# A change to a kernel

A Trainium2 kernel in Tile for eight cores. Each change is traced through the code before it is run; then its result is given, and at the end why.

## The inputs

From the reference program:

~~~python
D_MODEL = 2048
BATCH = 1
SEQ = 256
DEPTH = 2
N_META = 16
N_A_LAYERS = DEPTH // 2
N_B_LAYERS = DEPTH - N_A_LAYERS
D_RNN = 5 * D_MODEL // 4
N_GATE_BLOCKS = 16
GATE_BLOCK = D_RNN // N_GATE_BLOCKS
CONV_WIDTH = 4
LRU_C = 8.0
HEAD_DIM = 128
N_DIFF_HEADS = D_MODEL // (2 * HEAD_DIM)
QK_WIDTH = 2 * N_DIFF_HEADS * HEAD_DIM
V_WIDTH = N_DIFF_HEADS * 2 * HEAD_DIM
D_FF = 4 * D_MODEL
ROPE_THETA = 10000.0
Q_BLOCK = 128
NORM_EPS = 1e-6
SUBLN_EPS = 1e-5
kernel_name = "yoco_rglru_diffattn_hybrid"
_drawn_inputs = setup_float32
def setup_float32(seed: int = 0) -> dict:
    key = jax.random.key(0)
    ks = jax.random.split(key, 24)
    f32 = jnp.float32
    def nrm(k, shape, fan_in):
        return jax.random.normal(k, shape, f32) * (fan_in ** -0.5)
    def gain(k, shape):
        return 1.0 + 0.05 * jax.random.normal(k, shape, f32)
    u = jax.random.uniform(ks[10], (N_A_LAYERS, D_RNN), f32, minval=0.9, maxval=0.999)
    a0 = u ** (1.0 / LRU_C)
    a_lambda = jnp.log(a0) - jnp.log1p(-a0)
    return {
        "x": jax.random.normal(ks[0], (BATCH, SEQ, D_MODEL), f32),
        "meta_tokens": jax.random.normal(ks[1], (N_META, D_MODEL), f32),
        "a_norm_g": gain(ks[2], (N_A_LAYERS, D_MODEL)),
        "a_w_in": nrm(ks[3], (N_A_LAYERS, D_MODEL, 2 * D_RNN), D_MODEL),
        "a_conv_w": nrm(ks[4], (N_A_LAYERS, CONV_WIDTH, D_RNN), CONV_WIDTH),
        "a_conv_b": 0.02 * jax.random.normal(ks[5], (N_A_LAYERS, D_RNN), f32),
        "a_w_r": nrm(ks[6], (N_A_LAYERS, N_GATE_BLOCKS, GATE_BLOCK, GATE_BLOCK), GATE_BLOCK),
        "a_b_r": 0.02 * jax.random.normal(ks[7], (N_A_LAYERS, D_RNN), f32),
        "a_w_i": nrm(ks[8], (N_A_LAYERS, N_GATE_BLOCKS, GATE_BLOCK, GATE_BLOCK), GATE_BLOCK),
        "a_b_i": 0.02 * jax.random.normal(ks[9], (N_A_LAYERS, D_RNN), f32),
        "a_lambda": a_lambda,
        "a_w_out": nrm(ks[11], (N_A_LAYERS, D_RNN, D_MODEL), D_RNN),
        "kv_norm_g": gain(ks[12], (D_MODEL,)),
        "w_kv": nrm(ks[13], (D_MODEL, QK_WIDTH + V_WIDTH), D_MODEL),
        "b_norm_g": gain(ks[14], (N_B_LAYERS, D_MODEL)),
        "b_w_q": nrm(ks[15], (N_B_LAYERS, D_MODEL, QK_WIDTH), D_MODEL),
        "b_lambda": 0.1 * jax.random.normal(ks[16], (N_B_LAYERS, 4, HEAD_DIM), f32),
        "b_subln_g": gain(ks[17], (N_B_LAYERS, 2 * HEAD_DIM)),
        "b_w_o": nrm(ks[18], (N_B_LAYERS, V_WIDTH, D_MODEL), V_WIDTH),
        "mlp_norm_g": gain(ks[19], (DEPTH, D_MODEL)),
        "mlp_w1": nrm(ks[20], (DEPTH, D_MODEL, D_FF), D_MODEL),
        "mlp_w2": nrm(ks[21], (DEPTH, D_FF, D_MODEL), D_FF),
        "final_norm_g": gain(ks[22], (D_MODEL,)),
    }
def setup_float32(seed=0):
    import zlib
    import numpy as np
    out = dict(_drawn_inputs(seed))
    spreads = {}
    factors = {'a_b_r': 8.0, 'a_b_i': 8.0, 'kv_norm_g': 2.716, 'b_norm_g': 6.325, 'b_subln_g': 3.041}
    for name, (base, spread) in spreads.items():
        noise = np.random.default_rng([zlib.crc32(name.encode()), seed]).standard_normal(out[name].shape)
        drawn = base * np.exp(spread * noise) if base else spread * noise
        out[name] = __import__('jax').numpy.asarray(drawn.astype(out[name].dtype))
    for name, factor in factors.items():
        out[name] = (out[name] * factor).astype(out[name].dtype)
    return out
def setup_inputs():
    return {k: jnp.asarray(v).astype(jnp.bfloat16) for k, v in setup_float32(0).items()}
~~~

## The kernel

This version passes the check below. Parts that the changes do not touch are left out, as marked.

~~~python
import math
import numpy as np
import concourse.bass as bass
from concourse import mybir
SH = ("core_a", "core_b", "hbm")
BF = mybir.dt.bfloat16
FH = mybir.dt.float16
F32 = mybir.dt.float32
ALU = mybir.AluOpType
ACT = mybir.ActivationFunctionType
AX = mybir.AxisListType
NF = 8
# ... lines 13 to 15 left out
D = 2048
L = 272
META = 16
KT = 16
HALVES = ((0, 144), (144, 128))
TT = (((0, 16), (16, 128)), ((0, 128),))
QOFF = (16, 0)
EPS = 1e-6
# ... lines 24 to 29 stand in the diff
        "a_conv_w": (None, None, SH),
        "a_conv_b": (None, SH),
        "a_w_r": (None, SH, None, None),
        "a_b_r": (None, SH),
        "a_w_i": (None, SH, None, None),
        "a_b_i": (None, SH),
        "a_lambda": (None, SH),
        "a_w_out": (None, None, SH),
# ... lines 38 to 50 left out
def kernel(tc, ins, outs):
    nc = tc.nc
    pe, act, dve, pool_e, sp = nc.tensor, nc.scalar, nc.vector, nc.gpsimd, nc.sync
    x = ins["x"]
    rope_dram = nc.inline_tensor(_tables(), name="rope_tab")
    pid = sp.partition_id()
    with (
        tc.sbuf_pool(name="wp", bufs=1) as wp,
        tc.sbuf_pool(name="cp", bufs=1) as cp,
        tc.sbuf_pool(name="xp", bufs=1) as xp,
        tc.sbuf_pool(name="tp", bufs=2) as tp,
        tc.psum_pool(name="ps", bufs=8) as pp,
        tc.manual_schedule(),
    ):
        def bank(name="bank"):
            return pp.tile([128, 512], F32, name=name, tag="bank")
        def bankb(name="bankb", dt=BF):
            return pp.tile([128, 1024], dt, name=name, tag="bank")
        warm = cp.tile([128, 128], BF, name="warm")
        dve.memset(warm[:], 0.0)
        ident = cp.tile([128, 128], BF, name="ident")
        identf = cp.tile([128, 128], F32, name="identf")
        identh = cp.tile([128, 128], FH, name="identh")
        pool_e.memset(identf[:], 0.0)
        pool_e.affine_select(
            out=identf[:], in_=identf[:], compare_op=ALU.not_equal, fill=1.0,
            base=0, pattern=[[-1, 128]], channel_multiplier=1,
        )
        dve.tensor_copy(ident[:], identf[:])
        dve.tensor_copy(identh[:], identf[:])
        xm = xp.tile([16, D], BF, name="xm", tag="big3")
        xa = xp.tile([128, D], BF, name="xa", tag="big0")
        xb = xp.tile([128, D], BF, name="xb", tag="big1")
        xo = xp.tile([128, 3, 256], BF, name="xo")
        gl = cp.tile([54, 128], BF, name="gl")
        vl = cp.tile([8, 320], BF, name="vl")
        sp.dma_start(out=xa[:, 0:1024], in_=x[0, 0:128, 0:1024])
        act.dma_start(out=xm[:], in_=ins["meta_tokens"][:, :])
        act.dma_start(out=gl[0:16, :], in_=ins["a_norm_g"][0, :].rearrange("(k p) -> k p", p=128))
        sp.dma_start(out=xa[:, 1024:2048], in_=x[0, 0:128, 1024:2048])
# ... lines 91 to 93 left out
        wrn = wp.tile([128, KT, 320], BF, name="wrn", tag="WA")
        wga = wp.tile([128, KT, 320], BF, name="wga", tag="WB")
        for c in range(4):
            sp.dma_start(out=wrn[:, 4 * c:4 * c + 4, :], in_=ins["a_w_in"][0, c * 512:(c + 1) * 512, bass.ds(pid * 320 + 2560, 320)].rearrange("(k p) f -> p k f", p=128))
        gw = [cp.tile([128, 2, 320], BF, name=f"gw{i}") for i in range(3)]
        for t in (gw[1], gw[2], gw[0]):
            pool_e.memset(t[:], 0.0)
        for n, (w, b) in enumerate((("a_w_r", "a_b_r"), ("a_w_i", "a_b_i"))):
            pool_e.dma_start(out=gw[1][0:32, n, 0:160], in_=ins[w][0, 0, 128:160, :])
            pool_e.dma_start(out=gw[2][0:1, n, :], in_=ins[b][:, :])
        sp.dma_start(out=xb[:], in_=x[0, 128:256, :])
        for n, w in enumerate(("a_w_r", "a_w_i")):
            sp.dma_start(out=gw[0][:, n, 0:160], in_=ins[w][0, 0, 0:128, :])
            sp.dma_start(out=gw[1][32:128, n, 160:320], in_=ins[w][0, 1, 0:96, :])
            sp.dma_start(out=gw[2][64:128, n, 160:320], in_=ins[w][0, 1, 96:160, :])
        for c in range(4):
            sp.dma_start(out=wga[:, 4 * c:4 * c + 4, :], in_=ins["a_w_in"][0, c * 512:(c + 1) * 512, bass.ds(pid * 320, 320)].rearrange("(k p) f -> p k f", p=128))
        sp.dma_start(out=gl[16:32, :], in_=ins["kv_norm_g"][:].rearrange("(k p) -> k p", p=128))
        sp.dma_start(out=gl[32:48, :], in_=ins["b_norm_g"][0, :].rearrange("(k p) -> k p", p=128))
        sp.dma_start(out=gl[48:52, :], in_=ins["mlp_norm_g"][:, :].rearrange("l (j p) -> (l j) p", p=128))
        sp.dma_start(out=gl[52:54, :], in_=ins["b_subln_g"][0, :].rearrange("(j p) -> j p", p=128))
        sp.dma_start(out=xo[0:16, 0, :], in_=ins["meta_tokens"][:, bass.ds(pid * 256, 256)])
        sp.dma_start(out=xo[:, 1, :], in_=x[0, 0:128, bass.ds(pid * 256, 256)])
        sp.dma_start(out=xo[:, 2, :], in_=x[0, 128:256, bass.ds(pid * 256, 256)])
        wraw = wp.tile([128, 8192], BF, name="wraw")
        w2raw = wp.tile([128, 8192], BF, name="w2raw")
# ... lines 120 to 122 left out
        queue, gate, depth = [], [], [3]
        def wload(out, in_):
            d = sp.dma_start(out=out, in_=in_)
            if len(queue) >= depth[0]:
                tc.add_manual_dep(d.ins, queue[-depth[0]].ins.name, mybir.DependencyInfo(mybir.DependencyClass.Sync, mybir.DependencyReason.DATA), reason="bound the loads in flight")
            if gate:
                tc.add_manual_dep(d.ins, gate.pop().ins.name, mybir.DependencyInfo(mybir.DependencyClass.Sync, mybir.DependencyReason.DATA), reason="leave the DMA queues to the exchange")
# ... lines 130 to 132 left out
        def load_w1(l, cs):
            for c in cs:
                t = wp.tile([128, 8, 256], BF, name=f"w1_{l}_{c}", tag=f"w1_{c}")
                mp, kh = c // 2, c % 2
                wload(t[:], ins["mlp_w1"][l, kh * 1024:(kh + 1) * 1024, mp * 256:(mp + 1) * 256].rearrange("(k p) f -> p k f", p=128))
                W1[l, c] = t
        def load_w2(l, cs):
            for c in cs:
                if l == 0:
                    if c < 4:
                        t = w2raw[:, c * 2048:(c + 1) * 2048].rearrange("p (k f) -> p k f", k=8)
                    else:
                        t = wp.tile([128, 8, 256], BF, name=f"w2_{l}_{c}", tag=f"w2_{c}")
                    src = ins["mlp_w2"][0, bass.ds(pid * 1024, 1024), c * 256:(c + 1) * 256]
                else:
                    if c < 4:
                        t = wp.tile([128, 8, 256], BF, name=f"w2_{l}_{c}", tag=f"w2_{c + 4}")
                    else:
                        t = w2late[(c - 4) // 2][:, c % 2]
                    src = ins["mlp_w2"][1, c * 1024:(c + 1) * 1024, bass.ds(pid * 256, 256)]
                wload(t[:], src.rearrange("(k p) f -> p k f", p=128))
                W2[l, c] = t
        w2late = []
        rope = cp.tile([128, 2, L], FH, name="rope")
        lamb = cp.tile([128, 4, 128], BF, name="lamb")
        gfin = cp.tile([128, 256], BF, name="gfin")
        def load_misc():
            sp.dma_start(out=rope[:], in_=rope_dram[:, :, :])
            sp.dma_start(out=lamb[:], in_=ins["b_lambda"][0:1].to_broadcast([128, 4, 128]))
            sp.dma_start(out=gfin[:], in_=ins["final_norm_g"][:].unsqueeze(0).to_broadcast([128, 256]))
        def load_attn():
            wk = wp.tile([128, KT, 256], BF, name="wk", tag="WA")
            wq = wp.tile([128, KT, 256], BF, name="wq", tag="WB")
# ... lines 166 to 181 left out
        ones = cp.tile([128, 8], BF, name="ones")
        dve.memset(ones[:], 1.0)
        mask = cp.tile([128, 128], BF, name="mask")
        pool_e.memset(mask[:], 0.0)
        pool_e.affine_select(out=mask[:], in_=mask[:], compare_op=ALU.is_ge, fill=-1e30, base=0,
                             pattern=[[-1, 128]], channel_multiplier=1)
        rotT = cp.tile([128, 128], FH, name="rotT")
        pool_e.memset(rotT[:], 0.0)
        pool_e.affine_select(out=rotT[:], in_=rotT[:], compare_op=ALU.not_equal, fill=-1.0, base=-64,
                             pattern=[[-1, 128]], channel_multiplier=1)
        pool_e.affine_select(out=rotT[:], in_=rotT[:], compare_op=ALU.not_equal, fill=1.0, base=64,
                             pattern=[[-1, 128]], channel_multiplier=1)
        nhalf = cp.tile([128, 8], F32, name="nhalf")
        dve.memset(nhalf[:], -0.5)
# ... lines 196 to 198 left out
        diag = cp.tile([128, 3, 4, 128], BF, name="diag")
        rsm = [cp.tile([128, 2], F32, name=f"rsx{g}") for g in range(2)]
        ssx = [cp.tile([128, 2], F32, name=f"ssx{g}") for g in range(2)]
        rbx = [cp.tile([128, T], F32, name=f"rbx{g}") for g, (_, T) in enumerate(HALVES)]
        nlam = cp.tile([128, 1], F32, name="nlam")
        xT = [xp.tile([128, KT, T], BF, name=f"xT{g}", tag=f"xT{g}") for g, (_, T) in enumerate(HALVES)]
        xpre = xp.tile([128, 3, 3 + L], FH, name="xpre")
        hs = xp.tile([128, 3, L], F32, name="hs")
        for g in range(2):
            dve.memset(ssx[g][:], 0.0)
        dve.memset(prm[:], 0.0)
        dve.memset(xpre[:, :, 0:3], 0.0)
        pool_e.memset(hs[:], 0.0)
        ybuf = [xp.tile([128, 8, 2, T], FH, name=f"ybuf{g}") for g, (_, T) in enumerate(HALVES)]
        rbuf = ybuf
        y2buf = [xp.tile([128, 8, T], FH, name=f"y2buf{g}") for g, (_, T) in enumerate(HALVES)]
        hraw = [xp.tile([128, 8 * 2 * 144], BF, name=f"hraw{g}") for g in range(2)]
        hbuf = [hraw[g][:, 0:16 * T].rearrange("p (j r t) -> p j r t", r=8, j=2) for g, (_, T) in enumerate(HALVES)]
        sbuf_ = [[xp.tile([128, 8, 2], F32, name=f"sb{e}_{g}") for g in range(2)] for e in range(4)]
        everything = [t[:] for t in (*ybuf, *y2buf, *hraw, *sbuf_[0], *sbuf_[1], *sbuf_[2], *sbuf_[3], wraw, w2raw)]
        with tc.collective(replica_groups=G8, shared_outs=everything, sems=38) as cc:
# ... lines 220 to 222 left out
            wload(wo2[64:128, :, :], aw[256:320])
            def bcast(dst, src, pat, kind="repeat"):
                s = cc.sems[sem_i[0]]
                sem_i[0] += 1
                inc = cc.remote_dma_broadcast_einops(dst, src, remote_sem=s, **{kind: pat})
                cc.wait_inc(s, inc, acquire=[dst])
            def ftile(shape, name):
# ... lines 230 to 239 stand in the diff
                    m = pe.matmul(b[:, t0:t0 + n], rs[0:n, c:c + 1].to_broadcast([n, 128]), identf[0:n, 0:n], start=True, stop=True)
                dve.tensor_copy(dst, b[:, 0:dst.shape[1]])
                return m
            red = [None]
            def recv_stats(g, e, ncol):
# ... lines 245 to 251 stand in the diff
                row_bcast(rb[:], rs, tts)
                return rb
            def stats(g, e, tts):
                rs = recv_stats(g, e, len(tts))
                return rs, stats_row(g, rs, tts)
            def xt_pe(src, k4s):
                res = []
                for k4 in k4s:
                    b = bankb()
                    bv = b[:, 0:512].rearrange("p (k t) -> p k t", k=4)
                    for k in range(4):
                        kk = 4 * k4 + k
                        pe.transpose(bv[:, k, :], src[:, kk * 128:(kk + 1) * 128], ident[:])
                    res.append((k4, bv))
                return res
            def xt_ev(g, k4, bv, on_act):
                dst = xT[0][:, :, 16:144] if g == 0 else xT[1][:]
                if not on_act:
                    dve.tensor_tensor(out=dst[:, 4 * k4:4 * k4 + 4, :], in0=bv,
                                      in1=gT[:, 4 * k4:4 * k4 + 4].unsqueeze(2).to_broadcast([128, 4, 128]), op=ALU.mult)
                else:
                    for k in range(4):
                        kk = 4 * k4 + k
                        act.activation(dst[:, kk, :], bv[:, k, :], ACT.Copy, scale=gT[:, kk:kk + 1])
# ... lines 276 to 280 left out
            def bank3(g):
                T = HALVES[g][1]
                return bank()[:, 0:3 * T].rearrange("p (u t) -> p u t", u=3)
            def rb3(g):
                return rbx[g][:].unsqueeze(1).to_broadcast([128, 3, HALVES[g][1]])
            def xpre_ev(g, bs):
                t0, T = HALVES[g]
                if isinstance(bs, list):
                    for u in range(3):
                        dve.tensor_tensor(out=xpre[:, u, 3 + t0:3 + t0 + T], in0=bs[u][:, u, :], in1=rbx[g][:], op=ALU.mult)
                else:
                    dve.tensor_tensor(out=xpre[:, :, 3 + t0:3 + t0 + T], in0=bs, in1=rb3(g), op=ALU.mult)
            def conv(g):
                t0, T = HALVES[g]
                cb = bank()
# ... lines 296 to 300 left out
                dve.tensor_tensor(out=xr[:], in0=cbv, in1=prm[:, :, 4:5].to_broadcast([128, 3, T]), op=ALU.add)
                dve.memset(xr[0:1, 2, :], 1.0)
                return xr
            def gates(g, xr):
                T = HALVES[g][1]
                ths = []
                for n in range(2):
                    bv = bank3(g)
                    for u, ks in enumerate(((0, 1, 2), (0, 1, 2), (1, 2))):
# ... lines 310 to 312 left out
                    act.activation(th[:], bv, ACT.Tanh, scale=0.5)
                    ths.append(th)
                return ths
            def decay(g, th):
                T = HALVES[g][1]
                s = ftile([128, 3, T], "s")
                dve.scalar_tensor_tensor(out=s[:], in0=th[:], scalar=1.0, in1=sp4[:].unsqueeze(2).to_broadcast([128, 3, T]), op0=ALU.add, op1=ALU.mult)
                a = ftile([128, 3, T], "a")
                act.activation(a[:], s[:], ACT.Exp, scale=-1.0)
# ... lines 322 to 324 left out
                act.activation(a2[:], a[:], ACT.Square)
                return a, a2, tq
            def inp(ix, xr):
                dve.scalar_tensor_tensor(out=ix[:], in0=ix[:], scalar=1.0, in1=xr[:], op0=ALU.add, op1=ALU.mult)
            def root(a2, tq):
                dve.scalar_tensor_tensor(out=a2[:], in0=a2[:], scalar=1.0, in1=tq[:], op0=ALU.add, op1=ALU.mult)
                act.activation(a2[:], a2[:], ACT.Sqrt, scale=1.0 / 16.0)
            def inp2(ix, q):
                dve.tensor_tensor(out=ix[:], in0=ix[:], in1=q[:], op=ALU.mult)
            def gate_ev(g, bs):
                gx = htile([128, 3, HALVES[g][1]], "gx")
                dve.tensor_tensor(out=gx[:], in0=bs, in1=rb3(g), op=ALU.mult)
                return gx
            def gelu_poly(g, gx):
                u2 = htile([128, 3, HALVES[g][1]], "u2")
                dve.tensor_tensor(out=u2[:], in0=gx[:], in1=gx[:], op=ALU.mult)
                dve.tensor_scalar(out=u2[:], in0=u2[:], scalar1=0.044715, scalar2=1.0, op0=ALU.mult, op1=ALU.add)
                dve.tensor_tensor(out=u2[:], in0=u2[:], in1=gx[:], op=ALU.mult)
                return u2
            def gelu_tanh(u2):
                act.activation(u2[:], u2[:], ACT.Tanh, scale=GC0)
            def lru_scan(g, a, ix, us):
                t0, T = HALVES[g]
                for u in us:
                    init = 0.0 if g == 0 else hs[:, u, t0 - 1:t0]
                    dve.tensor_tensor_scan(out=hs[:, u, t0:t0 + T], data0=a[:, u, :], data1=ix[:, u, :], initial=init, op0=ALU.mult, op1=ALU.add)
            def lru_out(g, gx, u2, part):
# ... lines 352 to 355 left out
                dve.scalar_tensor_tensor(out=gg[:], in0=u2[:, us, :], scalar=1.0, in1=gx[:, us, :], op0=ALU.add, op1=ALU.mult)
                y = htile([128, n, T], "y")
                dve.tensor_tensor(out=y[:], in0=hs[:, us, t0:t0 + T], in1=gg[:], op=ALU.mult)
# ... lines 359 to 362 left out
            xoT = xp.tile([128, 2, L], BF, name="xoT")
            h = [xp.tile([128, 2, T], F32, name=f"h{g}") for g, (_, T) in enumerate(HALVES)]
            h2b = [xp.tile([128, 2, T], F32, name=f"h2_{g}") for g, (_, T) in enumerate(HALVES)]
            h3 = [xp.tile([128, 2, 128], F32, name=f"h3_{g}") for g in range(2)]
            xo_ps = [None]
            def own_residual():
                b = bankb()
                bv = b[:, 0:2 * L].rearrange("p (j t) -> p j t", j=2)
                for j in range(2):
                    cs = slice(j * 128, (j + 1) * 128)
                    pe.transpose(bv[:, j, 16:144], xo[:, 1, cs], ident[:])
                    pe.transpose(bv[:, j, 144:272], xo[:, 2, cs], ident[:])
                for j in range(2):
                    pe.transpose(bv[:, j, 0:16], xo[0:16, 0, j * 128:(j + 1) * 128], ident[0:16, 0:16])
                xo_ps[0] = bv
            def send_hj(hv, dst, gcol, j):
                n = hv.shape[2]
                hb = htile([128, n], "hb", BF)
                sc = 1.0 if gcol is None else gT[:, gcol + j:gcol + j + 1]
                if j == 0:
                    act.activation(hb[:], hv[:, j, :], ACT.Copy, scale=sc)
                elif gcol is None:
                    dve.tensor_copy(hb[:], hv[:, j, :])
                else:
                    dve.tensor_scalar(out=hb[:], in0=hv[:, j, :], scalar1=sc, scalar2=None, op0=ALU.mult)
                bcast(dst[:, j], hb[:], "R p t -> S p R t")
# ... lines 389 to 395 stand in the diff
                b = bank()
                for c, (c0, m) in enumerate(tts):
                    for j in range(2):
                        pe.matmul(b[0:m, c:c + 1], sq[:, j, c0:c0 + m], ones[:, 0:1], start=j == 0, stop=j == 1)
                ss = tp.tile([128, 2], F32, name="ss", tag=f"ss{g}", bufs=1)
                dve.memset(ss[:], 0.0)
                for c, (c0, m) in enumerate(tts):
                    dve.tensor_copy(ss[0:m, c:c + 1], b[0:m, c:c + 1])
                bcast(sbuf_[e][g][:], ss[:], "R p c -> S p R c")
            def wout(g, mid=None):
                t0, T = HALVES[g]
                first = None
                for j in range(2):
                    cs = slice(j * 128, (j + 1) * 128)
                    b = bank()[:, 0:T]
                    for r in range(8):
                        for blk in range(2):
                            m = pe.matmul(b, wo01[:, r, blk, cs], ybuf[g][:, r, blk, :], start=r == 0 and blk == 0, stop=False)
                            first = first or m
                    for r in range(8):
                        pe.matmul(b, wo2[64:128, r, cs], y2buf[g][64:128, r, :], start=False, stop=r == 7)
                    dve.tensor_tensor(out=h[g][:, j, :], in0=b, in1=xoT[:, j, t0:t0 + T], op=ALU.add)
                    send_hj(h[g][:], hbuf[g], 48, j)
# ... lines 419 to 434 stand in the diff
                    if mp == stat_at:
                        rb = stat_fn()
                    pend.append((mp, bv))
                    if rb is not None:
                        for i, v in pend:
                            rl = htile([128, 2, T], "rl")
                            dve.scalar_tensor_tensor(out=rl[:], in0=v, scalar=0.0, in1=rb[:].unsqueeze(1).to_broadcast([128, 2, T]), op0=ALU.max, op1=ALU.mult)
                            act.activation(o[:, 2 * i:2 * i + 2, :], rl[:], ACT.Square)
                        pend = []
                        if layer == 1 and g == 1 and mp % 2 == 1:
                            ag_send(1, o, mp // 2)
                    if hook:
                        hook(mp, 1)
                return o
            mlp_first = [None]
# ... lines 450 to 452 left out
            def mlp2_fm(g, o, hook):
                T = HALVES[g][1]
                part = xp.tile([128, 2, 8, T], FH, name="part", tag=f"big{g}")
                for j in range(2):
                    for s in range(4):
                        b = bank()
# ... lines 459 to 464 left out
                        else:
                            act.activation(part[:, j, 2 * s:2 * s + 2, :], bv, ACT.Copy)
                        if s == 3:
                            bcast(pbuf(g)[:, j], part[:, j], "R p S t -> S p R t", "rearrange")
                        hook(4 * j + s)
            def sum1(g, j):
                T = HALVES[g][1]
                b = bank()
                for r in range(8):
                    pe.matmul(b[:, 0:T], ident[:], pbuf(g)[:, j, r, :], start=r == 0, stop=r == 7)
                dve.tensor_tensor(out=h2b[g][:, j, :], in0=b[:, 0:T], in1=h[g][:, j, :], op=ALU.add)
# ... lines 476 to 479 left out
            def scale_some(nd, na):
                todo = [(ws, off, k) for ws, off in ((wk, 16), (wq, 32), (wv, 16)) for k in range(KT)]
                for q in range(nd + na):
# ... lines 483 to 486 left out
                    if q < nd:
                        dve.tensor_scalar(out=fh(ws)[:, k, :], in0=ws[:, k, :], scalar1=gT[:, off + k:off + k + 1], scalar2=None, op0=ALU.mult)
                    else:
                        act.activation(fh(ws)[:, k, :], ws[:, k, :], ACT.Copy, scale=gT[:, off + k:off + k + 1])
            kT = xp.tile([128, 2, L], FH, name="kT")
            qT = [xp.tile([128, 2, 128], FH, name=f"qT{g}") for g in range(2)]
            vt = [xp.tile([n, 256], FH, name=f"vt{i}") for i, n in enumerate((16, 128, 128))]
            def proj(g, ws, lo, n, mid=None):
                first, bs = None, []
                for j in range(2):
                    b = bank()[:, 0:n]
                    for k in KORD:
                        m = pe.matmul(b, fh(ws)[:, k, j * 128:(j + 1) * 128], hbuf[g][:, k % 2, k // 2, lo:lo + n], start=k == 0, stop=k == KT - 1)
                        first = first or m
                    bs.append(b)
                    if mid and j == 0:
                        mid()
                return bs, first
            def raw_ev(bv, rb, lo, n):
                raw = htile([128, 2, n], "raw")
                for j in range(2):
                    dve.tensor_tensor(out=raw[:, j, :], in0=bv[j], in1=rb[:, lo:lo + n], op=ALU.mult)
                return raw
            def rot_mm(raw, n):
                b2 = bank()
                pe.matmul(b2[:, 0:2 * n], rotT[:], raw[:].rearrange("p j t -> p (j t)"), start=True, stop=True)
                return b2
            def rot_ev(raw, b2, dst, t, n):
                t1 = htile([128, 2, n], "t1")
                dve.tensor_tensor(out=t1[:], in0=raw[:], in1=rope[:, 0:1, t:t + n].to_broadcast([128, 2, n]), op=ALU.mult)
                t2 = htile([128, 2, n], "t2")
                dve.tensor_tensor(out=t2[:], in0=b2[:, 0:2 * n].rearrange("p (j t) -> p j t", j=2), in1=rope[:, 1:2, t:t + n].to_broadcast([128, 2, n]), op=ALU.mult)
                dve.tensor_tensor(out=dst, in0=t1[:], in1=t2[:], op=ALU.add)
            def vproj(g, c, rs, mid=()):
                c0, n = TT[g][c]
                b = bank()
                for k in KORD:
                    pe.matmul(b[0:n, 0:256], hbuf[g][:, k % 2, k // 2, c0:c0 + n], fh(wv)[:, k, :], start=k == 0, stop=k == KT - 1)
                    for at_k, fn in mid:
                        if k == KORD[at_k]:
                            fn()
                act.activation(vt[c if g == 0 else 2][:], b[0:n, 0:256], ACT.Copy, scale=rs[0:n, c:c + 1])
            def vmeta(rb):
                b = bank()
                bv = b[:, 0:32].rearrange("p (j t) -> p j t", j=2)
                for j in range(2):
                    for k in KORD:
                        pe.matmul(bv[:, j, :], fh(wv)[:, k, j * 128:(j + 1) * 128], hbuf[0][:, k % 2, k // 2, 0:16], start=k == 0, stop=k == KT - 1)
                vm = htile([128, 2, 16], "vm")
                dve.tensor_tensor(out=vm[:], in0=bv, in1=rb[:, 0:16].unsqueeze(1).to_broadcast([128, 2, 16]), op=ALU.mult)
                return vm
            def vmeta_t(vm):
# ... lines 539 to 541 left out
                act.activation(vt[0][:], b[0:16, 0:256], ACT.Copy)
            def lam_calc():
                pr = ftile([128, 2, 128], "pr")
                lv = lamb[:].rearrange("p (a b) f -> p a b f", b=2)
                dve.tensor_tensor(out=pr[:], in0=lv[:, :, 0, :], in1=lv[:, :, 1, :], op=ALU.mult)
                dt_ = cp.tile([128, 2], F32, name="dt_")
                dve.tensor_reduce(out=dt_[:], in_=pr[:], axis=AX.X, op=ALU.add)
                ee = cp.tile([128, 2], F32, name="ee")
                act.activation(ee[:], dt_[:], ACT.Exp)
                dve.tensor_tensor(out=nlam[:], in0=ee[:, 1:2], in1=ee[:, 0:1], op=ALU.subtract)
                dve.tensor_scalar(out=nlam[:], in0=nlam[:], scalar1=LAM_INIT, scalar2=None, op0=ALU.subtract)
# ... lines 553 to 564 stand in the diff
            def softmax(g, bs):
                nk = 144 if g == 0 else 272
# ... lines 567 to 581 stand in the diff
            def attn_t(g, at):
                b = bankb(dt=FH)
                aT = htile([128, 3, 128], "aT")
                for i, (k0, n) in enumerate(KTILES[:2 + g]):
                    pe.transpose(b[0:n, i * 128:(i + 1) * 128], at[:, k0:k0 + n], identh[:])
                dve.tensor_copy(aT[0:16, 0, :], b[0:16, 0:128])
                dve.tensor_copy(aT[:, 1:2 + g, :], b[:, 128:(2 + g) * 128].rearrange("p (i q) -> p i q", q=128))
                return aT
            def attn_o(g, aT):
                o = bank()
                for i, (k0, n) in enumerate(KTILES[:2 + g]):
# ... lines 593 to 601 stand in the diff
            def attn_s(g, on):
                b = bankb(dt=FH)
                for j in range(2):
                    pe.transpose(b[:, j * 128:(j + 1) * 128], on[:, j * 128:(j + 1) * 128], identh[:])
                oT = htile([128, 2, 128], "oT")
                m = dve.tensor_tensor(out=oT[:], in0=b[:, 0:256].rearrange("p (j t) -> p j t", j=2), in1=gT[:, 52:54].unsqueeze(2).to_broadcast([128, 2, 128]), op=ALU.mult)
                bcast(ov(g), oT[:], "R p j t -> S p R j t")
                return m
# ... lines 610 to 615 left out
            def oproj(g):
                src = ov(g)
                first = None
                for j in range(2):
                    b = bank()[:, 0:128]
                    for k in range(KT):
                        m = pe.matmul(b, wo[k // 8][:, k % 8, j * 128:(j + 1) * 128], src[:, k // 2, k % 2, :], start=k == 0, stop=k == KT - 1)
                        first = first or m
                    dve.tensor_tensor(out=h3[g][:, j, :], in0=b, in1=h2b[g][:, j, QOFF[g]:QOFF[g] + 128], op=ALU.add)
                    send_hj(h3[g][:], hv3(g), 50, j)
                return send_q(h3[g][:]), first
            def agv(g):
                return (w2raw, wraw)[g][:].bitcast(FH).rearrange("p (c r m t) -> p c r m t", c=2, r=8, m=4)
# ... lines 629 to 646 stand in the diff
                    bcast(fv(g)[:, j], py[:], "R p f -> S p R f")
                    if hook:
                        hook(j)
            def fin2(g):
# ... lines 651 to 665 stand in the diff
                    pe.matmul(wbk[:, 0:128], warm[:], warm[:], start=True, stop=True)
            keep_warm(NWARM)
            b = bankb()
            pe.transpose(b[:, 0:16], gl[0:16, :], ident[0:16, 0:16])
            dve.tensor_copy(gT[:, 0:16], b[:, 0:16])
            b3 = bankb()
            bm = b3[:, 0:256].rearrange("p (k t) -> p k t", k=KT)
            for k in range(KT):
                pe.transpose(bm[:, k, :], xm[:, k * 128:(k + 1) * 128], ident[0:16, 0:16])
            xts = xt_pe(xa, range(4))
            b2 = bankb()
            for u in range(3):
# ... lines 678 to 689 stand in the diff
                for u in range(3):
# ... lines 691 to 704 stand in the diff
                xt_ev(1, *q, True)
            xrA = conv(0)
            dve.tensor_scalar(out=sp4[:], in0=sp4[:], scalar1=4.0, scalar2=None, op0=ALU.mult)
            for q in xts[2:]:
# ... lines 709 to 715 stand in the diff
            win(1, wrn, bsB, (0, 1), range(16))
            row_bcast(rbx[1][:], rsm[1], TT[1])
            win(1, wrn, bsB, (2,), range(16))
            root(a2A, tqA)
            xpre_ev(1, bsB)
            bsG = bank3(0)
            win(0, wga, bsG, (0, 1), range(16))
# ... lines 723 to 738 left out
            pe.transpose(b[:, 0:54], gl[0:54, :], ident[0:54, 0:54])
# ... lines 740 to 752 left out
            gate.append(g1)
# ... lines 754 to 758 left out
            gate.append(g1)
            depth[0] = 3
            load_w1(0, range(6, 8))
            load_w2(0, range(8))
# ... lines 763 to 767 left out
            oA = mlp1(0, 0, sA, 144, 1, lambda: stats(0, 0, TT[0])[1], lambda mp, j: send_s(hsB, 1, 0, TT[1]) if (mp, j) == (0, 0) else None)
            oB = mlp1(1, 0, sB, 128, 0, lambda: stats(1, 0, TT[1])[1])
            mlp2_fm(0, oA, lambda s: scale_some(3, 3))
            hold = []
            def mid(s):
# ... lines 773 to 775 left out
                if s == 2:
                    sum1(0, 1)
                    hold.append(send_q(h2b[0][:]))
                    gate.append(sq_ins[0])
                    load_w1(1, range(8))
                    load_w2(1, range(2))
# ... lines 782 to 795 left out
            sq = send_q(h2b[1][:])
            def sc0():
                late["at"] = scores(0)
                vmeta_t(vm)
            late = {}
            vproj(0, 1, rsA, ((3, sc0), (10, lambda: send_s(sq, 1, 1, TT[1]))))
            at = late["at"]
            aT = attn_t(0, at)
            rsB = recv_stats(1, 1, 1)
            def mid_k():
                late["on"] = attn_o(0, aT)
            kb, _ = proj(1, wk, 0, 128, mid_k)
            rbB = stats_row(1, rsB, TT[1])
            kr = raw_ev(kb, rbB, 0, 128)
            def mid_q():
                gate.append(attn_s(0, late["on"]))
                load_w2(1, range(2, 4))
                late["r"] = rot_mm(kr, 128)
            qb, _ = proj(1, wq, 0, 128, mid_q)
            rot_ev(kr, late["r"], kT[:, :, 144:272], 144, 128)
# ... lines 816 to 818 left out
            vproj(1, 0, rsB, ((7, mid_v),))
            sq, _ = oproj(0)
            bs1 = scores_mm(1)
            keep_warm(6)
            send_s(sq, 0, 2, ((0, 128),))
            at = softmax(1, bs1)
            keep_warm(10)
# ... lines 826 to 849 stand in the diff
                if j == 0:
                    fin2(0)
            mlp2_tm(1, mid5)
            fin2(1)
~~~

## The check

Each version is built for the chip and then run in the instruction-level simulator with its race detector on. The run must end, and the outputs must be finite and agree with the reference within bounds. A version can fail by a data race, a semaphore race, a deadlock, NaN or inf, wrong values, a read of memory that it has not written, or a refusal by the build. The simulator fills memory that was never written with NaN and refuses most reads of bytes that still belong to an earlier tile. Tile gives a tile its slot at its first write; tiles of one tag take their slots in the order in which the code first writes them, while other ready work may be reordered; a deadlock over slots is found when the kernel is built. The race detector takes semaphore waits and drains, with what follows from them, as order. Queue order serves between TensorE's matmuls and transposes, except in the row-tile case below; on another engine it does not order a compute instruction's write after an earlier compute instruction's read, whatever the distance. It also counts as data races, when nothing orders them, two engines on one PSUM bank and 32-partition quadrant, reads included; two matmuls from different row tiles of one tiling mode into one bank and quadrant; and two Pool instructions in which different Q7 cores both read or both write the same 16 partitions, the cores being counted from each operand's start partition. A wait on an engine's compute instruction covers its earlier compute instructions. Most reads of SBUF or PSUM bytes last written under another tensor's name are refused, padding included.

## Change 1, to the kernel above

~~~diff
--- before.py
+++ after.py
@@ -24,6 +24,7 @@
 SUB_EPS = 1e-5
 LAM_INIT = 0.8 - 0.6 * math.exp(-0.3)
 SCALE = 1.0 / math.sqrt(128.0)
+RD = 1.0 / math.sqrt(2048.0)
 GC0 = math.sqrt(2.0 / math.pi)
 def input_shard_spec():
     return {
@@ -230,10 +231,8 @@
                 return tp.tile(shape, F32, name=name, tag="F", bufs=NF)
             def htile(shape, name, dt=FH):
                 return tp.tile(shape, dt, name=name, tag="H", bufs=10)
-            def rstd(dst, ss, ncol, n, eps):
-                v = tp.tile([128, 2], F32, name="v")
-                dve.tensor_scalar(out=v[:, 0:ncol], in0=ss, scalar1=1.0 / n, scalar2=eps, op0=ALU.mult, op1=ALU.add)
-                pool_e.tensor_tensor(out=dst, in0=v[:, 0:ncol], in1=nhalf[:, 0:ncol], op=ALU.pow)
+            def rstd(dst, ms, eps):
+                pool_e.tensor_scalar(out=dst, in0=ms, scalar1=eps, scalar2=-0.5, op0=ALU.add, op1=ALU.pow)
             def row_bcast(dst, rs, tts):
                 b = bank()
                 for c, (t0, n) in enumerate(tts):
@@ -245,7 +244,7 @@
                 st = tp.tile([128, 2], F32, name="st", tag=f"st{g}", bufs=1)
                 red[0] = dve.tensor_reduce(out=st[:, 0:ncol], in_=sbuf_[e][g][:].rearrange("p r c -> p c r")[:, 0:ncol, :], axis=AX.X, op=ALU.add)
                 rs = cp.tile([128, 2], F32, name=f"rs{e}{g}")
-                rstd(rs[:, 0:ncol], st[:, 0:ncol], ncol, D, EPS)
+                rstd(rs[:, 0:ncol], st[:, 0:ncol], EPS)
                 return rs
             def stats_row(g, rs, tts):
                 rb = tp.tile([128, tts[-1][0] + tts[-1][1]], F32, name="rb1", tag=f"rb1{g}", bufs=1)
@@ -389,7 +388,7 @@
             sq_ins = [None]
             def send_q(hv):
                 sq = htile([128, 2, hv.shape[2]], "sq", BF)
-                sq_ins[0] = act.activation(sq[:], hv, ACT.Square)
+                sq_ins[0] = act.activation(sq[:], hv, ACT.Square, scale=RD)
                 return sq
             KORD = tuple(range(0, KT, 2)) + tuple(range(1, KT, 2))
             def send_s(sq, g, e, tts):
@@ -419,16 +418,18 @@
                 return send_q(h[g][:]), first
             def ag_send(g, o, c):
                 bcast(agv(g)[:, c], o[:, 4 * c:4 * c + 4, :], "R p m t -> S p R m t")
-            def mlp1(g, layer, src, T, stat_at, stat_fn, hook=None):
+            def mlp1(g, layer, src, T, stat_at, stat_fn, hook=None, mids={}):
                 o = xp.tile([128, 8, T], FH, name="actv", tag=f"big{2 + g}")
                 pend, rb = [], None
                 for mp in range(4):
                     b = bank()
                     bv = b[:, 0:2 * T].rearrange("p (j t) -> p j t", j=2)
                     for j in range(2):
-                        for k in KORD:
+                        for i, k in enumerate(KORD):
+                            if (mp, j, i) in mids:
+                                mids[mp, j, i]()
                             m = pe.matmul(bv[:, j, :], W1[layer, 2 * mp + k // 8][:, k % 8, j * 128:(j + 1) * 128], src(k), start=k == 0, stop=k == KT - 1)
-                            if mp == 1 and j == 1 and k == 0:
+                            if mp == 0 and j == 0 and k == 0:
                                 mlp_first[0] = m
                         if hook and j == 0:
                             hook(mp, 0)
@@ -553,12 +554,11 @@
             KTILES = ((0, 16), (16, 128), (144, 128))
             def scores_mm(g):
                 nk = 144 if g == 0 else 272
-                bs = []
-                for c in range(2):
-                    b = bank()
+                bs = [bank(), bank()]
+                for c in (1, 0):
+                    b = bs[c]
                     pe.matmul(b[:, 0:nk], qT[g][:, c, :], kT[:, c, 0:nk], start=True, stop=False)
                     pe.matmul(b[:, nk - 128:nk], ident[:], mask[:], start=False, stop=True)
-                    bs.append(b)
                 return bs
             def scores(g):
                 return softmax(g, scores_mm(g))
@@ -567,15 +567,17 @@
                 mx = tp.tile([128, 2], F32, name="mx")
                 e = ftile([128, 2, L], "e")
                 sm = tp.tile([128, 2], F32, name="sm")
-                for c, b in enumerate(bs):
+                rc = tp.tile([128, 2], F32, name="rc")
+                for c in (1, 0):
+                    b = bs[c]
                     dve.tensor_reduce(out=mx[:, c:c + 1], in_=b[:, 0:nk], axis=AX.X, op=ALU.max)
                     dve.tensor_scalar(out=mx[:, c:c + 1], in0=mx[:, c:c + 1], scalar1=-SCALE, scalar2=None, op0=ALU.mult)
                     act.activation(e[:, c, 0:nk], b[:, 0:nk], ACT.Exp, scale=SCALE, bias=mx[:, c:c + 1], accum_out=sm[:, c:c + 1])
-                rc = tp.tile([128, 2], F32, name="rc")
-                dve.reciprocal(rc[:], sm[:])
+                dve.reciprocal(rc[:, 1:2], sm[:, 1:2])
                 dve.tensor_tensor(out=rc[:, 1:2], in0=rc[:, 1:2], in1=nlam[:], op=ALU.mult)
                 t = ftile([128, L], "t")
                 dve.tensor_scalar(out=t[:, 0:nk], in0=e[:, 1, 0:nk], scalar1=rc[:, 1:2], scalar2=None, op0=ALU.mult)
+                dve.reciprocal(rc[:, 0:1], sm[:, 0:1])
                 at = htile([128, L], "at")
                 dve.scalar_tensor_tensor(out=at[:, 0:nk], in0=e[:, 0, 0:nk], scalar=rc[:, 0:1], in1=t[:, 0:nk], op0=ALU.mult, op1=ALU.add)
                 return at
@@ -593,9 +595,9 @@
                     pe.matmul(o[:, 0:256], aT[0:n, i, :], vt[i][:], start=i == 0, stop=i == 1 + g)
                 osq = htile([128, 256], "osq", BF)
                 so = tp.tile([128, 1], F32, name="so")
-                act.activation(osq[:], o[:, 0:256], ACT.Square, accum_out=so[:])
+                act.activation(osq[:], o[:, 0:256], ACT.Square, scale=1.0 / 16.0, accum_out=so[:])
                 ro = tp.tile([128, 1], F32, name="ro")
-                rstd(ro[:], so[:], 1, 256, SUB_EPS)
+                rstd(ro[:], so[:], SUB_EPS)
                 on = htile([128, 256], "on")
                 dve.tensor_scalar(out=on[:], in0=o[:, 0:256], scalar1=ro[:], scalar2=1.0 - LAM_INIT, op0=ALU.mult, op1=ALU.mult)
                 return on
@@ -629,18 +631,23 @@
             def fv(g):
                 return hraw[g][:, 0:2048].rearrange("p (j r f) -> p j r f", r=8, j=2)
             s4 = [cp.tile([128, 2], F32, name=f"s4_{g}") for g in range(2)]
+            hl = [xp.tile([128, 2, 2, 128], BF, name=f"hl{g}") for g in range(2)]
+            def split_h3(g):
+                dve.tensor_copy(hl[g][:, 0], h3[g][:])
+                dve.tensor_tensor(out=hl[g][:, 1], in0=h3[g][:], in1=hl[g][:, 0], op=ALU.subtract)
             def mlp2_tm(g, hook=None):
                 for j in range(2):
                     js = slice(j * 128, (j + 1) * 128)
                     b = bank()
-                    pe.matmul(b[:, 0:128], h3[g][:, j, :], identf[:], start=True, stop=False)
+                    for i in range(2):
+                        pe.matmul(b[:, 0:128], hl[g][:, i, j, :], ident[:], start=i == 0, stop=False)
                     for c in range(2):
                         for r in range(8):
                             for m in range(4):
                                 pe.matmul(b[:, 0:128], agv(g)[:, c, r, m, :], W2[1, r][:, 4 * c + m, js], start=False, stop=c == 1 and r == 7 and m == 3)
                     sc4 = htile([128, 128], "sc4", BF)
                     py = htile([128, 128], "py", BF)
-                    act.activation(sc4[:], b[:, 0:128], ACT.Square, accum_out=s4[g][:, j:j + 1])
+                    act.activation(sc4[:], b[:, 0:128], ACT.Square, scale=RD, accum_out=s4[g][:, j:j + 1])
                     if j == 1:
                         bcast(sbuf_[3][g][:], s4[g][:], "R p c -> S p R c")
                     dve.tensor_tensor(out=py[:], in0=b[:, 0:128], in1=gfin[:, js], op=ALU.mult)
@@ -651,15 +658,18 @@
                 st = tp.tile([128, 1], F32, name="st4")
                 dve.tensor_reduce(out=st[:], in_=sbuf_[3][g][:].rearrange("p r c -> p (r c)"), axis=AX.X, op=ALU.add)
                 ro = tp.tile([128, 1], F32, name="ro4")
-                rstd(ro[:], st[:], 1, D, EPS)
+                rstd(ro[:], st[:], EPS)
                 ot = xp.tile([128, 8, 2, 128], BF, name="ot", tag=f"xT{g}")
                 of = fv(g).rearrange("p j r f -> p r j f")
                 otf = ot[:].rearrange("p r j f -> p (r j f)")
-                for j in range(2):
-                    dve.tensor_scalar(out=ot[:, 0:4, j], in0=of[:, 0:4, j], scalar1=ro[:], scalar2=None, op0=ALU.mult)
-                    act.activation(ot[:, 4:8, j], of[:, 4:8, j], ACT.Copy, scale=ro[:])
-                sp.dma_start(out=outs[0][0, g * 128:(g + 1) * 128, 0:1024], in_=otf[:, 0:1024])
-                act.dma_start(out=outs[0][0, g * 128:(g + 1) * 128, 1024:2048], in_=otf[:, 1024:2048])
+                for i, (r0, r1) in enumerate(((0, 3), (3, 6), (6, 8))):
+                    for j in range(2):
+                        if i < 2:
+                            dve.tensor_scalar(out=ot[:, r0:r1, j], in0=of[:, r0:r1, j], scalar1=ro[:], scalar2=None, op0=ALU.mult)
+                        else:
+                            act.activation(ot[:, r0:r1, j], of[:, r0:r1, j], ACT.Copy, scale=ro[:])
+                    q = act if i == 2 else sp
+                    q.dma_start(out=outs[0][0, g * 128:(g + 1) * 128, r0 * 256:r1 * 256], in_=otf[:, r0 * 256:r1 * 256])
             def keep_warm(n):
                 wbk = bank()
                 for i in range(n):
@@ -678,12 +688,12 @@
                 pe.transpose(b2[:, 8 * u:8 * u + 6], vl[0:6, CH[u]:CH[u] + 128], ident[0:6, 0:6])
             dve.tensor_tensor(out=xT[0][:, :, 0:16], in0=bm, in1=gT[:, 0:16].unsqueeze(2).to_broadcast([128, KT, 16]), op=ALU.mult)
             scr = xp.tile([128, D], BF, name="scr", tag="big2")
-            act.activation(scr[0:16, :], xm[:], ACT.Square, accum_out=ssx[0][0:16, 0:1])
+            act.activation(scr[0:16, :], xm[:], ACT.Square, scale=RD, accum_out=ssx[0][0:16, 0:1])
             for q in xts:
                 xt_ev(0, *q, False)
             dve.tensor_copy(prm[:, :, 0:6], b2[:, 0:24].rearrange("p (u c) -> p u c", u=3)[:, :, 0:6])
             scr = xp.tile([128, D], BF, name="scr", tag="big2")
-            act.activation(scr[:], xa[:], ACT.Square, accum_out=ssx[0][:, 1:2])
+            act.activation(scr[:], xa[:], ACT.Square, scale=RD, accum_out=ssx[0][:, 1:2])
             act.activation(sp4[:], prm[:, :, 5], ACT.Softplus, scale=-1.0)
             bsA = [bank3(0) for _ in range(3)]
             for c in range(3):
@@ -691,14 +701,14 @@
                     win(0, wrn, bsA[u], (u,), range(4 * c, 4 * c + 4))
             for u in range(3):
                 if u == 1:
-                    rstd(rsm[0][:], ssx[0][:], 2, D, EPS)
+                    rstd(rsm[0][:], ssx[0][:], EPS)
                 for k in range(4):
                     dve.tensor_scalar(out=diag[:, u, k, :], in0=ident[:], scalar1=prm[:, u, k:k + 1], scalar2=None, op0=ALU.mult)
             for u in range(3):
                 win(0, wrn, bsA[u], (u,), range(12, 16))
             row_bcast(rbx[0][:], rsm[0], TT[0])
             scr = xp.tile([128, D], BF, name="scr", tag="big2")
-            act.activation(scr[:], xb[:], ACT.Square, accum_out=ssx[1][:, 0:1])
+            act.activation(scr[:], xb[:], ACT.Square, scale=RD, accum_out=ssx[1][:, 0:1])
             xpre_ev(0, bsA)
             xts = xt_pe(xb, range(4))
             for q in xts[:2]:
@@ -709,7 +719,7 @@
                 xt_ev(1, *q, False)
             bsG = bank3(0)
             thA, ixA = gates(0, xrA)
-            rstd(rsm[1][:, 0:1], ssx[1][:, 0:1], 1, D, EPS)
+            rstd(rsm[1][:, 0:1], ssx[1][:, 0:1], EPS)
             aA, a2A, tqA = decay(0, thA)
             inp(ixA, xrA)
             bsB = bank3(1)
@@ -826,24 +836,30 @@
             s3A = lambda k: hv3(0)[:, k % 2, k // 2, :]
             s3B = lambda k: hv3(1)[:, k % 2, k // 2, :]
             rs3 = recv_stats(0, 2, 1)
-            gate.append(red[0])
             w2late.extend(wp.tile([128, 2, 8, 256], BF, name=f"w2l{i}", tag=("WA", "WB")[i]) for i in range(2))
-            load_w2(1, range(4, 8))
             def mid2(mp, j):
+                if (mp, j) == (0, 0):
+                    gate.append(mlp_first[0])
+                    load_w2(1, range(4, 8))
                 if (mp, j) == (0, 1):
                     late["aT"] = attn_t(1, at)
-                if (mp, j) == (1, 0):
-                    late["on"] = attn_o(1, late["aT"])
-                if (mp, j) == (2, 0):
-                    attn_s(1, late["on"])
-                if (mp, j) == (3, 0):
-                    late["sq"] = oproj(1)[0]
-            oA = mlp1(0, 1, s3A, 128, 1, lambda: stats_row(0, rs3, ((0, 128),)), mid2)
+            def o_mid():
+                late["on"] = attn_o(1, late["aT"])
+            def s_mid():
+                r = stats_row(0, rs3, ((0, 128),))
+                attn_s(1, late["on"])
+                return r
+            def p_mid():
+                late["sq"] = oproj(1)[0]
+            oA = mlp1(0, 1, s3A, 128, 1, s_mid, mid2, {(1, 0, 8): o_mid, (3, 1, 0): p_mid})
             def mid4(mp, j):
                 if (mp, j) == (0, 0):
                     send_s(late["sq"], 1, 2, ((0, 128),))
                     ag_send(0, oA, 0)
                     ag_send(0, oA, 1)
+                if (mp, j) == (2, 1):
+                    split_h3(0)
+                    split_h3(1)
             mlp1(1, 1, s3B, 128, 1, lambda: stats(1, 2, ((0, 128),))[1], mid4)
             mlp2_tm(0)
             def mid5(j):
~~~

### Trace

1. Hunks in order.
- `RD` = 1/sqrt(2048) is added.
- `rstd` becomes one Pool `tensor_scalar` (add eps, pow -0.5); the `v` tile goes.
- `recv_stats` and `send_q` follow it; `send_q` squares with `scale=RD`.
- `mlp1` gains `mids`, and `mlp_first` moves to (0,0), k=0.
- `scores_mm` and `softmax` run c=1 before c=0; the reciprocal is split.
- `attn_o` squares with 1/16.
- `hl` and `split_h3` are new; `mlp2_tm` takes bf16 hi and lo through `ident`.
- `fin2` is cut into three pieces and three stores.
- `ssx` squares are scaled.
- Layer-1 hooks move: gate of `load_w2(1, range(4, 8))`, `attn_o(1)`, `attn_s(1)`, `oproj(1)`, splits.

2. Does every `rstd` input now hold a mean? Old: sum/n + eps. The callers are `st` (from `send_q`, each square x²/2048), `rsm[0]` and `rsm[1]` (three `ssx` squares, all with `scale=RD`), `so` (scale 1/16, so x²/256, n was 256), and `st4` (from `s4`, scaled by RD). The Trainium skill's ScalarE page gives func(scale*in+bias), so the scale is squared as needed. `ssx[0]` rows 16 to 127 of column 0 are memset 0 and give 1e-6^-0.5 = 1000, finite; `row_bcast` uses only `rs[0:n]`. A bf16 square keeps its relative precision when scaled. The values agree.

3. Is the new Pool instruction legal? `pool_e.tensor_scalar(out=dst, in0=ms, ... op1=ALU.pow)`: `ssx`, `st`, `so`, `st4` are all SBUF fp32, so no PSUM operand reaches Pool. Operands start at partition 0, so each core keeps its 16 partitions. The base is at least eps. Tile puts the semaphore between the DVE or ACT writer and the Pool read. Pow on Pool was already used with `nhalf`. This closes.

4. `mlp1` loop. KORD = 0,2,..,14,1,3,..,15. Trip (0,0,i=0): k=0, start=True, `mlp_first` is set. Trip (1,0,i=8): k=1, so `o_mid` runs with the j=0 group half done. Does its matmul disturb that group? `attn_o` opens its own `bank()`; two live tiles never share a bank and `first_mm` clears only its own bank, so the partial sum stays. `late["aT"]` was stored by `hook(mp, 1)` at mp=0. The last key (3,1,0) runs `p_mid` after j=0 stopped and before j=1 starts; the old hook (3,0) stood at the same point. The loop name `i` is reused by `for i, v in pend`, but that loop begins after the k loop has ended, so no index is corrupted.

5. Banks live at the peak: mp=0 and mp=1 waiting in `pend`, `o`, the row-broadcast bank, and the transposed `on` bank. That is five of eight. `o` is freed by `on` (DVE), which waits on PE, ACT and Pool. The pending banks are freed after `s_mid` returns; `s_mid` needs PE, DVE, ACT and Pool work that stands earlier. No slot cycle. H slots: `at`, `aT`, `osq`, `on`, `oT` and `rl` stay under ten.

6. `s_mid`: at stat_at=1, `stats_row` then `attn_s(1, late["on"])`. `late["on"]` exists from (1,0,8). `attn_s` was at (2,0), so it now issues one j-group sooner. Could a peer's broadcast into `ov(1)` reach bytes this core still reads? The definition of `ov` is in the omitted lines. What stood between the old and new positions was only local mp=2 matmuls; the remote waits before it (`recv_stats(0, 2, 1)`, `recv_stats(1, 1, 1)`, and the `hv3(0)` reads of mp=0) still stand before it. No cross-core wait was removed from ahead of it. The broadcast count is the same, so the 38 semaphores still suffice, and all cores number them alike.

7. Weight gate. `gate.append(mlp_first[0])` in `mid2(0,0)` runs after the j=0 matmuls exist, so the value is the layer-1 matmul. The next `load_w2` pops it in its first `wload`. The removed `gate.append(red[0])` was paired with a pop as well, so nothing is left over. Do the loads still respect `wk` and `wq`? `w2late` shares tags WA and WB; Tile releases them after the `proj` reads. A cycle would need `mlp_first` to depend on these loads; it reads `W1[1, 0]` loaded far earlier. `W2[1, 4..7]` is filled before `mlp2_tm(0)` reads it.

8. `scores_mm` first writes bs[1], then bs[0]; only the write order assigns slots. In `softmax`, c=1 fills mx, e and sm column 1, then c=0. `reciprocal(rc[:, 1:2])` reads a column written by `accum_out`; `rc[:, 0:1]` is written before `scalar=rc[:, 0:1]`. DVE and ACT reads of one score bank are chained through `mx`. The columns are disjoint or ordered.

9. `hl[g]` is [128,2,2,128] bf16. `split_h3` writes index 0 with bf16(h3), index 1 with the remainder. It runs at mid4 (2,1); `h3[0]` comes from `oproj(0)` and `h3[1]` from `p_mid`, both earlier. `mlp2_tm` reads `hl[g][:, i, j, :]`, 128 by 128, against bf16 `ident`: start only at i=0, stop at the last W2 matmul. hi+lo keeps about 16 bits of h3. DVE inputs and outputs are SBUF on partition 0.

10. Space: `hl` adds 1024 B twice, 2 KiB per partition, and the `v` tile leaves. The total cannot be formed from the printed lines alone; whether 2 KiB remain stays open.

11. `fin2`: r 0..2 and 3..5 on DVE, 6..7 on ACT; stores cover columns 0 to 768, 768 to 1536, 1536 to 2048, exactly the 2048 in the order r*256 + j*128 + f. Each store reads only slices written just before it; Tile orders engine to DMA. What each store reads of the `ot` slot of tag `xT{g}` is fully written before it.

12. Forecast: every changed access closes on a printed line. The riskiest is `o_mid` inside an open accumulation group, which the separate bank closes. The residual doubts are the hidden layout behind `ov(1)` and the added 2 KiB. A pass is expected.

Verdict before the run: it passes the check (chance of passing: 80 in 100).

### Result

The version was refused by the build.

~~~text
AssertionError: tensor_scalar on nc.gpsimd: op0=add and op1=pow must each be one of bypass, add, subtract, mult, max, min, is_equal, is_gt, is_ge, is_le, is_lt, the Pool engine's TENSOR_SCALAR op set (neuron-cc: NCC_IXCG966 "Instruction engine check failed (Pool)"; a bit-vector op pair is a Vector-engine-only form there, NCC_IBIR766). not_equal and the bit-vector ops run on nc.vector.tensor_scalar; divide, pow, mod and abs_max on neither engine's tensor_scalar
~~~

## Trying a fix

The build refuses a `tensor_scalar` on `nc.gpsimd` with `op0=add` and `op1=pow`: `add` is in the listed Pool set, `pow` is not, and on neither engine's `tensor_scalar`. Only the new body of `rstd` issues that pair, so its first call, the one for `rsm[0]`, would already raise it, and all five callers share the line. Step 3 took pow as proven on Pool, but the passing kernel had it in `pool_e.tensor_tensor` with `nhalf`, another instruction. A repair can add eps with a permitted op and take the power by `tensor_tensor`. Both can stay on Pool, in place in `dst`, so the mean inputs stay and neither the DVE step nor the tile `v` returns. `nhalf` is still allocated and filled. No other printed line uses `pow`.

~~~diff
--- before.py
+++ after.py
@@ -233,5 +233,6 @@
                 return tp.tile(shape, dt, name=name, tag="H", bufs=10)
             def rstd(dst, ms, eps):
-                pool_e.tensor_scalar(out=dst, in0=ms, scalar1=eps, scalar2=-0.5, op0=ALU.add, op1=ALU.pow)
+                pool_e.tensor_scalar(out=dst, in0=ms, scalar1=eps, scalar2=None, op0=ALU.add)
+                pool_e.tensor_tensor(out=dst, in0=dst, in1=nhalf[:, 0:dst.shape[1]], op=ALU.pow)
             def row_bcast(dst, rs, tts):
                 b = bank()
~~~

`add` is in the permitted set and the `tensor_tensor` power passed before. `dst` has one or two columns, within the eight of `nhalf`. All operands start at partition 0, so each Q7 core reads only what it wrote, and Tile orders the second instruction after the first. No tile or semaphore is added. The remaining risk is a fault that the refusal hid: the 2 KiB of `hl`, the earlier send into `ov(1)`, or the moved weight gate. Chance of passing: 77 in 100.

The patched version passed the check.

The run confirms that the split form of `rstd` builds and that the refusal hid no second fault that the check finds; the patched version was not run on a chip. The patch cures the fault for the check and gives up only the single Pool instruction. "each Q7 core reads only what it wrote" is false: the add reads `ms`, written by DVE or ACT, and the power also reads `nhalf`, filled by `dve.memset`.

## Why change 1 failed

The rule that decides the case comes from the message: each of the two ops of a Pool `tensor_scalar` has to be in that instruction's own list. Before the change the scalar ops `mult` and `add` ran on DVE, and the power went through Pool's `tensor_tensor` with `nhalf`, which kept these lines legal. The build stops on the instruction form alone; no value, slot or semaphore is involved.

On a chip. The build refuses this version, so no program exists and nothing reaches a chip.

The trace in hindsight. Step 3 went wrong. It asked "Is the new Pool instruction legal?" and checked memory, start partitions and the sign of the base, then closed on "Pow on Pool was already used with `nhalf`." It did not check that an op allowed in `tensor_tensor` is also allowed in `tensor_scalar`.

The printed code held a warning. The old `rstd` used two instructions on two engines and a constant tile `nhalf` of -0.5, though an immediate would have been simpler. That pointed to a restriction on the scalar form, though it did not prove one; the op list itself is in the message.

Step 8 holds: the columns of `rc` are safe, and for each c the `Exp` takes as its bias the `mx[:, c:c + 1]` that DVE computed from the same bank, so the two reads of that bank are ordered. Step 10 left the 2 KiB of `hl` open; the patched version keeps `hl` and builds, so the space is there. Step 6 says that "only local mp=2 matmuls" stood between the old and new positions of `attn_s(1)`. That is not exact: the DVE and ACT work that drains the pending banks of mp=0 and mp=1 stood there too. That work is local as well, so no cross-core access was passed over. Step 12 says that every changed access closes on a printed line, but the layout behind `ov(1)` is in left-out lines, as the same step admits; it expected a pass with step 3 counted as closed.

To carry over. When a change moves an ALU op such as pow from `tensor_tensor` to `tensor_scalar` on Pool, check the op against that instruction's own op set; a passing use in the other instruction shows nothing about it.
